# Chunked WKV recurrence: decayed weighted average of values over time

A Trainium2 kernel in Tile, and a series of changes to it. Each change is traced through the code, then its result is given.

The kernel cuts 2048 time steps into 16 chunks of 128, each split into two halves of 64, and handles four batches at a time, which gives 64 work items. For each item PE forms prefix exponents in `X`, the scalar engine takes `ACT.Exp` into the ring `EZR`, and DVE multiplies by the values. For each chunk `sums`, `turn`, the state steps and `turn_back` carry the running state across, and `inject` writes it into the ring by DMA. `den` and `num` then build denominator and numerator in PSUM, and the output is the numerator times a reciprocal taken through `ACT.Ln` and `ACT.Exp`. A list scheduler in Python with modelled costs fixes the order in which steps are emitted, `K` keeps that program order, and dependencies tracked on the tiles supply the semaphores.

## The reference

~~~python
import numpy as np
def setup_inputs():
    batch, seq_len, d_model = (16, 2048, 256)
    return {'w': np.random.randn(d_model).astype(np.float32) * 0.1, 'u': np.random.randn(d_model).astype(np.float32), 'k': np.random.randn(batch, seq_len, d_model).astype(np.float32), 'v': np.random.randn(batch, seq_len, d_model).astype(np.float32)}
def reference(w: np.ndarray, u: np.ndarray, k: np.ndarray, v: np.ndarray) -> np.ndarray:
    batch, seq_len, d_model = k.shape
    output = np.zeros_like(v)
    for b in range(batch):
        aa = np.zeros(d_model, dtype=np.float32)
        bb = np.zeros(d_model, dtype=np.float32)
        pp = np.full(d_model, -1e+38, dtype=np.float32)
        for t in range(seq_len):
            kk = k[b, t, :].copy()
            vv = v[b, t, :].copy()
            ww = u + kk
            qq = np.maximum(pp, ww)
            e1 = np.exp(pp - qq)
            e2 = np.exp(ww - qq)
            output[b, t, :] = (e1 * aa + e2 * vv) / (e1 * bb + e2 + 1e-08)
            ww = pp - w + kk
            qq = np.maximum(ww, kk)
            e1 = np.exp(ww - qq)
            e2 = np.exp(kk - qq)
            aa = e1 * aa + e2 * vv
            bb = e1 * bb + e2
            pp = qq
    return output.astype(np.float32)
import numpy as _np_drawn
_drawn = setup_inputs
def setup_inputs():
    _np_drawn.random.seed(64133007)
    return _drawn()
~~~

## The kernel

This version passes the check below.

~~~python
from contextlib import ExitStack
import concourse.bass as bass
import concourse.tile as tile
from concourse import bass_utils, mybir
from concourse._compat import with_exitstack
F32 = mybir.dt.float32
F32R = mybir.dt.float32r
BF16 = mybir.dt.bfloat16
ALU = mybir.AluOpType
ACT = mybir.ActivationFunctionType
@with_exitstack
def kernel_body(
    ctx: ExitStack,
    tc: tile.TileContext,
    w: bass.AP,
    u: bass.AP,
    k: bass.AP,
    v: bass.AP,
    out: bass.AP,
):
    nc = tc.nc
    K = tc.keep_in_program_order
    PE, DVE, SC, POOL, SP = nc.tensor, nc.vector, nc.scalar, nc.gpsimd, nc.sync
    B, T, Dm = k.shape
    HS = 64
    TC = 2 * HS
    NST = T // TC
    D = 2 * Dm
    NP = 4 * NST
    RING = 12
    LAG = 10
    BYSP = 4
    EARLY = 10
    NK, NV, NVB, NRD, NOT = 8, 8, 2, 2, 3
    RS = 2.0 ** -20
    CAP = 54.0
    BIG = 1e30
    SLOT = 3.9
    LINK = 0.06
    consts = ctx.enter_context(tc.tile_pool(name="consts", bufs=1))
    kpool = ctx.enter_context(tc.tile_pool(name="kpool", bufs=NK))
    vpool = ctx.enter_context(tc.tile_pool(name="vpool", bufs=NV))
    vbpool = ctx.enter_context(tc.tile_pool(name="vbpool", bufs=NVB))
    rpool = ctx.enter_context(tc.tile_pool(name="rpool", bufs=NRD))
    opool = ctx.enter_context(tc.tile_pool(name="opool", bufs=NOT))
    small = ctx.enter_context(tc.tile_pool(name="small", bufs=2))
    psx = ctx.enter_context(tc.tile_pool(name="psx", bufs=1, space=bass.MemoryType.PSUM))
    psn = ctx.enter_context(tc.tile_pool(name="psn", bufs=1, space=bass.MemoryType.PSUM))
    pst = ctx.enter_context(tc.tile_pool(name="pst", bufs=1, space=bass.MemoryType.PSUM))
    pss = ctx.enter_context(tc.tile_pool(name="pss", bufs=1, space=bass.MemoryType.PSUM))
    GE, NE = ALU.is_ge, ALU.not_equal
    def select(ap, cmp, fill, base, cm, pattern):
        K(POOL.affine_select(out=ap, in_=ap, pattern=pattern, compare_op=cmp,
                             fill=fill, base=base, channel_multiplier=cm))
    def matrix(name, dt):
        return consts.tile([128, 128], dt, tag=name, name=name)
    def fill(ap, value):
        K(DVE.memset(ap.bitcast(F32) if ap.dtype == F32R else ap, value))
    def rows_of(x, n):
        c, p = divmod(n, 4)
        return x[4 * p:4 * p + 4, c * TC:(c + 1) * TC, :].rearrange("n t d -> t n d")
    KR, VR, VB = {}, {}, {}
    def load_k(n):
        if n < BYSP:
            KR[n] = vpool.tile([128, 4, Dm], F32, tag="vr", name="kf")
            K(SP.dma_start(out=KR[n], in_=rows_of(k, n)))
        else:
            KR[n] = kpool.tile([128, 4, Dm], F32R, tag="kr", name="kr")
            K(POOL.dma_start(out=KR[n], in_=rows_of(k, n)))
    def load_v(n):
        vr = vpool.tile([128, 4, Dm], F32, tag="vr", name="vr")
        K((SP if n < BYSP else POOL).dma_start(out=vr, in_=rows_of(v, n)))
        VR[n] = vr
    WU = consts.tile([128, 2, Dm], F32R, tag="WU", name="WU")
    def rows_wu(x, g0):
        K(POOL.dma_start(out=WU[g0::32, :, :], in_=bass.AP(
            tensor=x.tensor, offset=x.offset, ap=[[0, (128 - g0 + 31) // 32], [0, 2], list(x.ap[0])])))
    load_k(0)
    rows_wu(w, 0)
    rows_wu(u, 65)
    K(SC.preload_act_table_set("natural_log_exp_and_others"))
    Z = consts.tile([128, D], BF16, tag="Z", name="Z")
    K(DVE.memset(Z, 0.0))
    M1, I1 = matrix("M1", F32), matrix("I1", F32)
    K(DVE.memset(M1, -1.0))
    K(DVE.memset(I1, 0.0))
    idle = pss.tile([128, D], F32, tag="st", name="idle")
    for j in range(10):
        K(PE.matmul(idle, Z[:, 0:128], Z, start=True, stop=True, skip_group_check=True))
    select(M1, GE, 0.0, -1, -1, [[1, 128]])
    select(I1, NE, 1.0, 0, -1, [[1, 128]])
    COf = matrix("COf", F32)
    for h in range(2):
        K(POOL.iota(COf[HS * h:HS * h + HS, :], pattern=[[0, 2], [1, HS]], base=-HS // 2 - h, channel_multiplier=0,
                    allow_small_or_imprecise_dtypes=True))
    for g in (2, 3):
        select(COf, NE, 1.0, -32 * g - 1, 1, [[0, 128]])
    NLE, NLZ, CO = matrix("NLE", F32R), matrix("NLZ", F32R), matrix("CO", F32R)
    K(DVE.tensor_scalar(NLE, M1, 0.5, None, ALU.add))
    for h in range(2):
        fill(NLE[HS * h:HS * h + HS, HS * (1 - h):HS * (2 - h)], 0.0)
    K(DVE.tensor_tensor(NLZ, NLE, I1, ALU.add))
    K(DVE.tensor_copy(CO, COf))
    OH = consts.tile([128, 56], BF16, tag="OH", name="OH")
    fill(OH, 0.0)
    for h in range(2):
        fill(OH[HS * h:HS * h + HS, 22 + h:23 + h], 1.0)
        fill(OH[HS * h:HS * h + 1, 30 + h:31 + h], 1.0)
    Sel = consts.tile([128, 3, 2, 2, 4, 2], F32, tag="Sel", name="Sel")
    fill(Sel, 0.0)
    Lx = matrix("Lx", F32)
    K(POOL.tensor_scalar(Lx, M1, -1.0, None, ALU.mult))
    for h in range(2):
        select(Lx, NE, 1.0, -(HS * h + HS - 1), 1, [[0, 128]])
    SelM = Sel.rearrange("p a h x c i -> p (a h x c i)")
    def make_selector():
        for j, r in ((0, 64), (1, 0), (2, 8)):
            for h in range(2):
                select(Sel[:, j, h], NE, 1.0, -r - h, 1, [[-16, 2], [-2, 4], [-32, 2]])
    mats = {name: matrix(name, BF16) for name in ("Id", "IdN", "L", "LN")}
    def make_matrices():
        for h in range(2):
            fill(Lx[HS * h:HS * h + HS, HS * (1 - h):HS * (2 - h)], 0.0)
        for name, x, s in (("Id", I1, 1.0), ("IdN", I1, RS), ("L", Lx, 1.0), ("LN", Lx, RS)):
            K(DVE.tensor_single_scalar(mats[name], x, s, op=ALU.mult))
    EZR = consts.tile([128, 4, RING, 2, D], BF16, tag="EZR", name="EZR")
    def ez(n):
        return EZR[:, :, n % RING]
    X = psx.tile([128, 2, 2, D], F32, tag="X", name="X")
    def round_k(n):
        kr = kpool.tile([128, 4, Dm], F32R, tag="kr", name="kr")
        K(DVE.tensor_copy(kr, KR[n]))
        KR[n] = kr
    def logs(n, q, a):
        km = KR[n].rearrange("p (i n) d -> p i (n d)", i=2)
        for i in range(2):
            g = 32 * (2 * q + i)
            K(PE.matmul(X[:, a, i, :], CO[g:g + 1 + q, :], WU[g:g + 1 + q].rearrange("p n d -> p (n d)"),
                        start=True, stop=False, tile_position=(g, 0), skip_group_check=True))
        for i in range(2):
            K(PE.matmul(X[:, a, i, :], (NLE, NLZ)[q], km[:, i, :], start=False, stop=True, skip_group_check=True))
    def exps(n, q, a):
        K(SC.activation(ez(n)[:, q], X[:, a], ACT.Exp))
    def cast_v(n):
        vb = vbpool.tile([128, 4, Dm], BF16, tag="vb", name="vb")
        K((DVE if n < EARLY else POOL).tensor_copy(vb, VR.pop(n)))
        VB[n] = vb
    def times_v(n):
        vb = VB.pop(n).rearrange("p (i n) d -> p i (n d)", i=2)
        K(DVE.tensor_mul(ez(n)[:, 2:4], ez(n)[:, 0:2], vb.unsqueeze(1).broadcast_to([128, 2, 2, D])))
    AS, D1, L1, A0, FR, BC, A2 = range(7)
    U_of = [consts.tile([128, 7, 32, 3], F32, tag=f"U{j}", name=f"U{j}") for j in range(2)]
    G_of = [consts.tile([128, 3, 32, 3], F32, tag=f"G{j}", name=f"G{j}") for j in range(2)]
    TB_of = [consts.tile([128, 2, 32, 3], F32, tag=f"TB{j}", name=f"TB{j}") for j in range(2)]
    CB_of = [consts.tile([128, 4, 128], BF16, tag=f"CB{j}", name=f"CB{j}") for j in range(2)]
    AB = consts.tile([128, 2, 32, 3], F32, tag="AB", name="AB")
    st = {}
    def state_start():
        for j in range(2):
            K(POOL.memset(CB_of[j], 0.0))
            K(POOL.memset(U_of[j][:, FR, :, 0:1], -BIG))
            K(POOL.memset(G_of[j][:, :, :, 0:1], 0.0))
        K(POOL.memset(U_of[0][:, D1, :, 0:1], -100.0))
        K(POOL.memset(U_of[0][:, L1, :, 0:1], 0.0))
        K(POOL.memset(TB_of[0][:, :, :, 0:1], 0.0))
    def sums(n):
        c, p = divmod(n, 4)
        if p == 0:
            st[c, "tot"] = pst.tile([128, 256], F32, tag="tot", name="tot")
        t = st[c, "tot"]
        for x in range(2):
            s = 22 - 16 * x - 2 * p
            for j in range(4):
                q, i = divmod(j, 2)
                K(PE.matmul(t[32 * j:32 * j + 32, :], OH[:, s:s + 32], ez(n)[:, 2 * q, i, 256 * x:256 * x + 256],
                            start=p == 0 and x == 0, stop=p == 3 and x == 1,
                            tile_position=(0, 32 * j), skip_group_check=True))
    def copy_sums(c):
        ts = small.tile([128, 256], F32, tag="ts", name="ts")
        K(DVE.tensor_copy(ts, st.pop((c, "tot"))))
        st[c, "ts"] = ts
    def turn(c):
        TS = pss.tile([128, 6, 2, 2, 8], F32, tag="st", name="TS")
        ts = st.pop((c, "ts"))
        for b in range(2):
            K(PE.matmul(TS[:, :, :, b, :], ts[:, 128 * b:128 * b + 128], SelM, start=True, stop=True,
                        skip_group_check=True))
        st[c, "TSp"] = TS
    def copy_turn(c):
        TS = small.tile([128, 6, 32], F32, tag="TS", name="TS")
        K(DVE.tensor_copy(TS, st.pop((c, "TSp")).rearrange("p a x b m -> p a (x b m)")))
        st[c, "TS"] = TS
    def state_logs(c):
        K(SC.activation(U_of[c % 2][:, D1:D1 + 2, :, 1:3],
                        st[c, "TS"][:, 2:6, :].rearrange("p (a h) x -> p a x h", a=2), ACT.Ln))
    def state_frames(c):
        U = U_of[c % 2]
        K(DVE.tensor_tensor(U[:, FR, :, 1:3], U[:, L1, :, 0:2], U[:, L1, :, 1:3], ALU.add))
        flat = [U[:, j].rearrange("p x h -> p (x h)") for j in (AS, FR, D1)]
        K(DVE.tensor_tensor_scan(flat[0], flat[1], flat[2], 0.0, ALU.add, ALU.max))
    def state_offsets(c):
        U = U_of[c % 2]
        K(DVE.tensor_tensor(U[:, BC, :, 1:3], U[:, AS, :, 0:2], U[:, FR, :, 1:3], ALU.add))
        K(DVE.tensor_tensor(U[:, A0, :, 1:3], U[:, AS, :, 1:3], U[:, BC, :, 1:3], ALU.subtract))
        K(DVE.tensor_scalar(U[:, A2, :, 1:3], U[:, BC, :, 1:3], -1.0, -CAP, ALU.mult, ALU.max))
    def state_next(c):
        K(DVE.tensor_copy(U_of[(c + 1) % 2][:, D1:D1 + 2, :, 0], U_of[c % 2][:, AS:L1 + 1:2, :, 2]))
    def state_weights(c):
        K(SC.activation(G_of[c % 2][:, :, :, 1:3], U_of[c % 2][:, 0:7:3, :, 1:3], ACT.Exp, scale=-1.0))
    def state_chain(c):
        G, TB, TS = G_of[c % 2], TB_of[c % 2], st.pop((c, "TS"))
        K(DVE.tensor_mul(TB[:, :, :, 1:3], TS[:, 0:4, :].rearrange("p (a h) x -> p a x h", a=2),
                         G[:, 0, :, 1:3].unsqueeze(1).broadcast_to([128, 2, 32, 2])))
        for a in range(2):
            K(DVE.tensor_tensor_scan(AB[:, a].rearrange("p x h -> p (x h)"), G[:, 1].rearrange("p x h -> p (x h)"),
                                     TB[:, a].rearrange("p x h -> p (x h)"), 0.0, ALU.mult, ALU.add))
    def state_spread(c):
        CB, G = CB_of[c % 2], G_of[c % 2]
        K(DVE.tensor_mul(bass.AP(tensor=CB.tensor, offset=CB.offset, ap=[list(CB.ap[0]), [64, 2], [32, 2], [129, 4], [4, 8]]),
                         AB[:, :, :, 0:2].rearrange("p a (b m) h -> p a h b m", b=4),
                         G[:, 2, :, 1:3].rearrange("p (b m) h -> p h b m", b=4).unsqueeze(1).broadcast_to([128, 2, 2, 4, 8])))
    def state_keep(c):
        K(DVE.tensor_copy(TB_of[(c + 1) % 2][:, :, :, 0], AB[:, :, :, 2]))
    def turn_back(c):
        CT = pss.tile([128, 128], F32, tag="st", name="CT")
        for b in range(4):
            K(PE.matmul(CT, CB_of[c % 2][:, b, :], mats["Id"], start=b == 0, stop=b == 3, skip_group_check=True))
        st[c, "CT"] = CT
    def copy_back(c):
        cb = small.tile([128, 128], BF16, tag="cb", name="cb")
        K(DVE.tensor_copy(cb, st.pop((c, "CT"))))
        st[c, "cb"] = cb
    def inject(c):
        cb = st.pop((c, "cb"))
        r0 = 4 * c % RING
        for q in (1, 0):
            for h in range(2):
                r, x = HS * h + HS - 1, 32 * (2 * q + h)
                K(SP.dma_start(
                    out=EZR[r:r + 1, 2 * (1 - q), r0:r0 + 4, :, :].rearrange("o p i (b x) -> o (p i b) x", b=4),
                    in_=cb[x:x + 32, :]))
    RD, NUM, OT = {}, {}, {}
    def apply(out_tile, n, names, q0):
        for s in range(2):
            for i in range(2):
                for h in range(2):
                    r, o = HS * h, HS * ((h + i) % 2)
                    K(PE.matmul(out_tile[o:o + HS, i, :], mats[names[s]][r:r + HS, r:r + HS],
                                ez(n)[r:r + HS, q0 + s, i, :], start=s == 0, stop=s == 1,
                                tile_position=(r, o), skip_group_check=True))
    def den(n, a):
        apply(X[:, a], n, ("L", "Id"), 0)
    def log_den(n, a):
        rd = rpool.tile([128, 2, D], F32, tag="rd", name="rd")
        K(SC.activation(rd, X[:, a], ACT.Ln, scale=RS))
        RD[n] = rd
    def inverse(n):
        K(SC.activation(RD[n], RD[n], ACT.Exp, scale=-1.0))
    def num(n):
        NUM[n] = psn.tile([128, 2, D], F32, tag="num", name="num")
        apply(NUM[n], n, ("LN", "IdN"), 2)
    def mult(n):
        o = opool.tile([128, 4, Dm], F32, tag="ot", name="ot")
        K(DVE.tensor_mul(o.rearrange("p (i n) d -> p i (n d)", i=2), NUM.pop(n), RD.pop(n)))
        OT[n] = o
    def store(n):
        c, p = divmod(n, 4)
        o = OT.pop(n)
        K(SP.dma_start(out=out[4 * p:4 * p + 2, c * TC:(c + 1) * TC, :].rearrange("n t d -> t n d"), in_=o[:, 0:2, :]))
        for h in range(2):
            t0 = c * TC + HS * (1 - h)
            K(SP.dma_start(out=out[4 * p + 2:4 * p + 4, t0:t0 + HS, :].rearrange("n t d -> t n d"),
                           in_=o[HS * h:HS * h + HS, 2:4, :]))
    ops = {}
    def step(name, eng, cost, fn, args=(), after=(), behind=(), due=0.0, port=False, take=None, give=(), move=None):
        ops[name] = dict(eng=eng, cost=cost, fn=fn, args=args, after=after, behind=behind, due=due, port=port,
                         take=take, give=give, move=move)
    for n in range(NP):
        c = n // 4
        t = SLOT * n
        e = LAG * SLOT
        last = SLOT * (4 * c + 3)
        early = n < BYSP
        q = "SP" if early else "POOL"
        qc = 0.6 if early else 0.85
        if n:
            step(("LK", n), q, qc, load_k, (n,), behind=[("LK", n - 1)], due=t - 14 * SLOT, take=("V", -1 - n) if early else ("K", n), move=0.524)
            step(("LV", n), q, qc, load_v, (n,), behind=[("LV", n - 1)], due=t - 9 * SLOT, take=("V", n), move=0.524)
        else:
            step(("LK", n), "-", 0.0, None, take=("V", -1 - n), move=0.524)
            step(("LV", n), q, qc, load_v, (n,), take=("V", n), move=0.524)
        if early:
            step(("RK", n), "DVE", 0.7, round_k, (n,), [("LK", n)], due=t - 2 * SLOT, port=True, take=("K", n),
                 give=[("V", -1 - n)])
        src = ("RK", n) if early else ("LK", n)
        for j in range(2):
            step(("L", j, n), "PE", 0.8, logs, (n, j), [src], [("L", 1 - j, n - 1 + j)], t - 1.5 * SLOT, take=("X", (j, n)),
                 give=[("K", n)] if j else [])
            step(("X", j, n), "ACT", 0.94, exps, (n, j), [("L", j, n), ("NUM", n - RING), ("S", n - RING)],
                 [("X", 1 - j, n - 1 + j)], t, give=[("X", (j, n))])
        step(("CV", n), "DVE" if n < EARLY else "POOL", 0.7 if n < EARLY else 1.05, cast_v, (n,), [("LV", n)],
             [("CV", n - 1)], t, True, ("VB", n), [("V", n)])
        step(("TV", n), "DVE", 1.25, times_v, (n,), [("X", 1, n), ("CV", n)], [("TV", n - 1)], t + 2 * SLOT, True,
             None, [("VB", n)])
        step(("S", n), "PE", 0.32, sums, (n,), [("TV", n)] + ([("CS", c - 1)] if n % 4 == 0 else []), [("S", n - 1)],
             t + 3 * SLOT)
        if n % 4 == 3:
            chain = (("CS", "DVE", 0.40, copy_sums, ("S", n)), ("TU", "PE", 0.60, turn, ("CS", c), ("BK", c - 1)),
                     ("CT", "DVE", 0.33, copy_turn, ("TU", c)), ("SL", "ACT", 0.30, state_logs, ("CT", c)),
                     ("FR", "DVE", 0.55, state_frames, ("SL", c), ("SN", c - 1)),
                     ("OF", "DVE", 0.50, state_offsets, ("FR", c)), ("SW", "ACT", 0.35, state_weights, ("OF", c)),
                     ("CH", "DVE", 0.95, state_chain, ("SW", c), ("KP", c - 1)),
                     ("SS", "DVE", 0.43, state_spread, ("CH", c)), ("TK", "PE", 0.35, turn_back, ("SS", c)),
                     ("BK", "DVE", 0.29, copy_back, ("TK", c)))
            for name, eng, cost, fn, *after in chain:
                step((name, c), eng, cost, fn, (c,), after, due=last + 1)
            step(("IN", c), "SP", 2.4, inject, (c,), [("BK", c)], due=last - 9, move=0.0)
            if c + 1 < NST:
                step(("SN", c), "DVE", 0.20, state_next, (c,), [("OF", c)], due=last + 2 * SLOT)
                step(("KP", c), "DVE", 0.20, state_keep, (c,), [("CH", c)], due=last + 2 * SLOT)
        step(("DEN", n), "PE", 0.55, den, (n,), [("IN", c)], [("DEN", n - 1)], t + e, take=("X", ("d", n)))
        step(("LN", n), "ACT", 0.95, log_den, (n,), [("DEN", n)], [("INV", n - 1)], t + e, take=("RD", n),
             give=[("X", ("d", n))])
        step(("INV", n), "ACT", 0.95, inverse, (n,), [("LN", n)], due=t + e)
        step(("NUM", n), "PE", 0.55, num, (n,), [("IN", c), ("TV", n)], [("NUM", n - 1)], t + e + 1, take=("N", n))
        step(("MUL", n), "DVE", 1.26, mult, (n,), [("NUM", n), ("INV", n)], [("MUL", n - 1)], t + e + 2, take=("OT", n),
             give=[("N", n), ("RD", n)])
        step(("ST", n), "SP", 1.6, store, (n,), [("MUL", n)], due=t + e + 4, move=0.524)
        step(("SD", n), "-", 0.0, None, after=[("ST", n)], give=[("OT", n)])
    step("sel", "POOL", 3.6, make_selector, due=0)
    step("start", "POOL", 1.6, state_start, due=1)
    step("mats", "DVE", 1.3, make_matrices, due=6 * SLOT)
    for name in ops:
        if name[0] == "TU":
            ops[name]["after"].append("sel")
        elif name[0] in ("SL", "FR"):
            ops[name]["after"].append("start")
        elif name[0] in ("DEN", "NUM", "TK"):
            ops[name]["after"].append("mats")
    free = {"K": NK, "V": NV, "X": 2, "N": 1, "RD": NRD, "OT": NOT, "VB": NVB}
    free = {x: [(0.0, j) for j in range(m)] for x, m in free.items()}
    at = {"POOL": 3.5, "SP": 1.3, "ACT": 5.0, "DVE": 4.5, "PE": 5.6, "-": 0.0}
    need, users = {}, {}
    for name, o in ops.items():
        o["after"] = [(x, 1) for x in o["after"] if x in ops] + [(x, 0) for x in o["behind"] if x in ops]
        need[name] = len(o["after"])
        for x, kind in o["after"]:
            users.setdefault(x, []).append((name, kind))
    ready = {name: 0.0 for name in ops if not need[name]}
    held, port, hbm, out_end = {}, 0.0, 0.0, 0.0
    while ready:
        best = {}
        for name, t in ready.items():
            o = ops[name]
            t = max(t, at[o["eng"]], port if o["port"] else 0.0)
            if o["take"]:
                if not free[o["take"][0]]:
                    continue
                t = max(t, min(free[o["take"][0]])[0])
            best.setdefault(o["eng"], []).append((t, o["due"], name))
        pick = []
        for eng, some in best.items():
            t0 = min(some, key=lambda x: x[0])[0]
            pick.append(min((x for x in some if x[0] <= t0 + 0.2), key=lambda x: x[1]))
        t, _, name = min(pick, key=lambda x: x[:2])
        o = ops[name]
        del ready[name]
        end = t + o["cost"]
        if o["eng"] != "-":
            at[o["eng"]] = end
        if o["port"]:
            port = end
        args = list(o["args"])
        if o["take"]:
            buf = min(free[o["take"][0]])
            free[o["take"][0]].remove(buf)
            held[o["take"]] = buf[1]
            if o["take"][0] == "X":
                args.append(buf[1])
        elif o["give"] and o["give"][0][0] == "X":
            args.append(held[o["give"][0]])
        if name[0] == "LN":
            args.append(held["X", ("d", name[1])])
        done = end + LINK
        if o["move"] is not None:
            rate = 0.35 if end < 36 else 0.40
            if name[0] == "ST":
                out_end = max(out_end, end + 0.3) + o["move"] / rate * (2 if hbm > end else 1)
                hbm += o["move"] / rate
                done = out_end + 1.6
            else:
                hbm = max(hbm, end + 0.3) + o["move"] / rate
                done = max(end + 1.9, hbm + 1.6 if o["move"] else 0.0)
        for x in o["give"]:
            free[x[0]].append((done, held.pop(x)))
        if o["fn"]:
            o["fn"](*args)
        for x, kind in users.get(name, ()):
            need[x] -= 1
            ops[x]["when"] = max(ops[x].get("when", 0.0), done if kind else end)
            if not need[x]:
                ready[x] = ops[x]["when"]
    assert not any(need.values())
_INS = ['w', 'u', 'k', 'v']
_OUTS = [((16, 2048, 256), 'float32')]
def kernel(**inputs):
    import numpy as _np
    import concourse.bacc as _bacc
    import concourse.tile as _tile
    from concourse import mybir as _mybir
    from concourse.bass_utils import run_bass_kernel_spmd as _run
    nc = _bacc.Bacc("TRN2", target_bir_lowering=False, num_devices=1)
    arrays, args = {}, []
    for name in _INS:
        a = _np.ascontiguousarray(inputs[name])
        if a.dtype.kind in "iu":
            a = a.astype(_np.int64)
        arrays[f"in_{name}_dram"] = a
        args.append(nc.dram_tensor(f"in_{name}_dram", a.shape, _mybir.dt.from_np(a.dtype), kind="ExternalInput").ap())
    for i, (shape, dtype) in enumerate(_OUTS):
        dt = _mybir.dt.from_np(_np.dtype(dtype))
        args.append(nc.dram_tensor(f"out_{i}_dram", shape, dt, kind="ExternalOutput").ap())
    with _tile.TileContext(nc) as tc:
        kernel_body(tc, *args)
    r = _run(nc, [arrays], core_ids=[0])
    got = tuple(r.results[0][f"out_{i}_dram"] for i in range(len(_OUTS)))
    return got[0]
~~~

## The check

Each version is built for the chip and then run in the instruction-level simulator with its race detector on. The run must end, and the outputs must be finite and agree with the reference within bounds. A version can fail by a data race (a PSUM bank conflict among them), a semaphore race, a deadlock, NaN or inf, wrong values, a read of memory that it has not written, or a refusal by the build. The simulator fills memory that was never written with NaN and refuses most reads of bytes that still belong to an earlier tile. Tile gives a tile its slot at its first write; tiles of one tag take their slots in the order in which the code first writes them, while other ready work may be reordered; a deadlock over slots is found when the kernel is built.

## Change 1, to the kernel above

~~~diff
--- before.py
+++ after.py
@@ -37,6 +37,7 @@
     BIG = 1e30
     SLOT = 3.9
     LINK = 0.06
+    SPARE = 0.25
     consts = ctx.enter_context(tc.tile_pool(name="consts", bufs=1))
     kpool = ctx.enter_context(tc.tile_pool(name="kpool", bufs=NK))
     vpool = ctx.enter_context(tc.tile_pool(name="vpool", bufs=NV))
@@ -84,9 +85,11 @@
     M1, I1 = matrix("M1", F32), matrix("I1", F32)
     K(DVE.memset(M1, -1.0))
     K(DVE.memset(I1, 0.0))
-    idle = pss.tile([128, D], F32, tag="st", name="idle")
-    for j in range(10):
-        K(PE.matmul(idle, Z[:, 0:128], Z, start=True, stop=True, skip_group_check=True))
+    TOT = pst.tile([128, 2, 256], F32, tag="tot", name="TOT")
+    def zeros(m):
+        for j in range(m):
+            K(PE.matmul(TOT[:, 1, :], Z[:, 0:128], Z[:, 0:256], start=True, stop=True, skip_group_check=True))
+    zeros(20)
     select(M1, GE, 0.0, -1, -1, [[1, 128]])
     select(I1, NE, 1.0, 0, -1, [[1, 128]])
     COf = matrix("COf", F32)
@@ -165,9 +168,7 @@
         K(POOL.memset(TB_of[0][:, :, :, 0:1], 0.0))
     def sums(n):
         c, p = divmod(n, 4)
-        if p == 0:
-            st[c, "tot"] = pst.tile([128, 256], F32, tag="tot", name="tot")
-        t = st[c, "tot"]
+        t = TOT[:, 0, :]
         for x in range(2):
             s = 22 - 16 * x - 2 * p
             for j in range(4):
@@ -177,7 +178,7 @@
                             tile_position=(0, 32 * j), skip_group_check=True))
     def copy_sums(c):
         ts = small.tile([128, 256], F32, tag="ts", name="ts")
-        K(DVE.tensor_copy(ts, st.pop((c, "tot"))))
+        K(DVE.tensor_copy(ts, TOT[:, 0, :]))
         st[c, "ts"] = ts
     def turn(c):
         TS = pss.tile([128, 6, 2, 2, 8], F32, tag="st", name="TS")
@@ -347,6 +348,7 @@
         for x, kind in o["after"]:
             users.setdefault(x, []).append((name, kind))
     ready = {name: 0.0 for name in ops if not need[name]}
+    pe = at["PE"]
     held, port, hbm, out_end = {}, 0.0, 0.0, 0.0
     while ready:
         best = {}
@@ -370,6 +372,9 @@
             at[o["eng"]] = end
         if o["port"]:
             port = end
+        if o["eng"] == "PE":
+            zeros(int((t - pe - SPARE) / 0.11) if t > pe + SPARE else 0)
+            pe = end
         args = list(o["args"])
         if o["take"]:
             buf = min(free[o["take"][0]])
~~~

This change replaces the `idle` and per-chunk `tot` tiles with one tile `TOT`, whose second half takes zero matmuls at the start and, at 0.11 per matmul, in modelled PE gaps. Two things are to be checked: whether the partial sums that `sums` builds in `TOT[:, 0, :]` survive every `zeros` call issued between them, and whether `copy_sums` reads `TOT[:, 0, :]` before the next chunk overwrites it.

`TOT` holds 2 × 256 fp32 per partition, 2 KiB, so both halves lie in one PSUM bank. `sums` has `start=p == 0 and x == 0`, so the matmuls for p = 1, 2, 3 must add. Each `zeros` matmul writes 128 partitions with `start=True`. The Trainium skill's page "PSUM — Partial Sum Buffer" states that this clears the written-bits of the whole bank in every quadrant written, and that the next matmul without it overwrites.

In the loop's own times `("S", 2)` leaves PE at 17.70, and the next PE step, `("L", 0, 6)`, waits for its load until 18.77. That gap emits int(0.82 / 0.11) = 7 zero matmuls before `("S", 3)`. This step then overwrites all 32 rows of each quadrant, and its `OH` slices are nonzero only in the rows for p = 3. The rows for p = 0, 1, 2 become zero.

`("CS", c)` follows `("S", 4c + 3)`, and `("S", 4c + 4)` lists `("CS", c)`, so the copy is ordered. It carries the zeros into `TS`, where `state_logs` takes `ACT.Ln` of zero.

Verdict: it produces NaN or inf.

Result: the version produced NaN or inf.

~~~text
NonfiniteError: dt.float32@TS_397_set+64:[[192, 128], [64, 2], [1, 32], [32, 2]]_acted has 12288 nonfinite elements, 75%
~~~

## Change 2, to the kernel above

~~~diff
--- before.py
+++ after.py
@@ -37,6 +37,7 @@
     BIG = 1e30
     SLOT = 3.9
     LINK = 0.06
+    SPARE = 0.25
     consts = ctx.enter_context(tc.tile_pool(name="consts", bufs=1))
     kpool = ctx.enter_context(tc.tile_pool(name="kpool", bufs=NK))
     vpool = ctx.enter_context(tc.tile_pool(name="vpool", bufs=NV))
@@ -84,9 +85,11 @@
     M1, I1 = matrix("M1", F32), matrix("I1", F32)
     K(DVE.memset(M1, -1.0))
     K(DVE.memset(I1, 0.0))
-    idle = pss.tile([128, D], F32, tag="st", name="idle")
-    for j in range(10):
-        K(PE.matmul(idle, Z[:, 0:128], Z, start=True, stop=True, skip_group_check=True))
+    TOT = pst.tile([128, 2, 256], F32, tag="tot", name="TOT")
+    def zeros(m):
+        for j in range(m):
+            K(PE.matmul(TOT[:, 1, :], Z[:, 0:128], Z[:, 0:256], start=True, stop=True, skip_group_check=True))
+    zeros(20)
     select(M1, GE, 0.0, -1, -1, [[1, 128]])
     select(I1, NE, 1.0, 0, -1, [[1, 128]])
     COf = matrix("COf", F32)
@@ -165,9 +168,7 @@
         K(POOL.memset(TB_of[0][:, :, :, 0:1], 0.0))
     def sums(n):
         c, p = divmod(n, 4)
-        if p == 0:
-            st[c, "tot"] = pst.tile([128, 256], F32, tag="tot", name="tot")
-        t = st[c, "tot"]
+        t = TOT[:, 0, :]
         for x in range(2):
             s = 22 - 16 * x - 2 * p
             for j in range(4):
@@ -177,7 +178,7 @@
                             tile_position=(0, 32 * j), skip_group_check=True))
     def copy_sums(c):
         ts = small.tile([128, 256], F32, tag="ts", name="ts")
-        K(DVE.tensor_copy(ts, st.pop((c, "tot"))))
+        K(DVE.tensor_copy(ts, TOT[:, 0, :]))
         st[c, "ts"] = ts
     def turn(c):
         TS = pss.tile([128, 6, 2, 2, 8], F32, tag="st", name="TS")
@@ -347,6 +348,7 @@
         for x, kind in o["after"]:
             users.setdefault(x, []).append((name, kind))
     ready = {name: 0.0 for name in ops if not need[name]}
+    pe = at["PE"]
     held, port, hbm, out_end = {}, 0.0, 0.0, 0.0
     while ready:
         best = {}
@@ -370,6 +372,9 @@
             at[o["eng"]] = end
         if o["port"]:
             port = end
+        if o["eng"] == "PE":
+            zeros(int((t - pe - SPARE) / 0.085) if t > pe + SPARE else 0)
+            pe = end
         args = list(o["args"])
         if o["take"]:
             buf = min(free[o["take"][0]])
~~~

This change keeps the sums and the filler matmuls in two halves of one tile `TOT`, and fills modelled PE gaps with one zero matmul per 0.085. Two things are to be checked: whether each `copy_sums` is ordered between its own chunk's last `sums` and the next chunk's first, and whether `start=True` in `zeros` leaves the accumulation open in `TOT[:, 0, :]` intact.

`("CS", c)` has `("S", n)` with n = 4c + 3 in its `after`, and `("S", 4c + 4)` has `("CS", c)` in its own. All three touch `TOT[:, 0, :]`, so the copy stands between the two chunks.

Per chunk and quadrant `sums` issues eight matmuls of 32 rows, each nonzero in four rows, and only the one with p = 0, x = 0 has `start=True`. The halves of `TOT` are 1 KiB each and share a 2 KiB bank. By the Trainium skill's page "PSUM — Partial Sum Buffer", a start matmul clears the bits of the whole bank over the quadrants it writes, whichever columns it writes. `zeros` writes all four quadrants.

The model leaves PE idle from 17.70, the end of `("S", 2)`, until 18.77, when `("L", 0, 6)` has its load, so int(0.82 / 0.085) = 9 zero matmuls are emitted there. `("S", 3)` finds the bits clear: x = 0 replaces the sums and x = 1 adds. Of 32 rows per quadrant 24 are now zero. `copy_sums` and `turn` bring them to `TS`, and `state_logs` takes `ACT.Ln` of zero.

Verdict: it produces NaN or inf.

Result: the version produced NaN or inf.

~~~text
NonfiniteError: dt.float32@TS_399_set+64:[[192, 128], [64, 2], [1, 32], [32, 2]]_acted has 12288 nonfinite elements, 75%
~~~

## Change 3, to the kernel above

~~~diff
--- before.py
+++ after.py
@@ -84,9 +84,12 @@
     M1, I1 = matrix("M1", F32), matrix("I1", F32)
     K(DVE.memset(M1, -1.0))
     K(DVE.memset(I1, 0.0))
-    idle = pss.tile([128, D], F32, tag="st", name="idle")
-    for j in range(10):
-        K(PE.matmul(idle, Z[:, 0:128], Z, start=True, stop=True, skip_group_check=True))
+    TOT = pst.tile([128, 256], F32, tag="tot", name="TOT")
+    TURN = pss.tile([128, 512], F32, tag="turn", name="TURN")
+    def zeros(m):
+        for j in range(m):
+            K(PE.matmul(TURN[:, 320:512], Z[:, 0:128], Z[:, 0:192], start=True, stop=True, skip_group_check=True))
+    zeros(26)
     select(M1, GE, 0.0, -1, -1, [[1, 128]])
     select(I1, NE, 1.0, 0, -1, [[1, 128]])
     COf = matrix("COf", F32)
~~~

This change replaces the `idle` warm-up with 26 zero matmuls into a new tile `TURN` and declares `TOT`, while `sums`, `turn` and `turn_back` keep allocating their own tiles. Two things are to be checked: whether the unwritten `TOT` leaves the single `tot` slot available to `sums`, and whether the tags `turn` and `st` of `pss` fit in PSUM's eight banks together with `psx`, `psn` and `pst`.

`TOT` is a tile of tag `tot` in `pst`, which has `bufs=1`, and no line writes or reads it. A tile takes its slot at its first write, so `TOT` takes none. The tiles that `sums` allocates have the same 256 fp32 per partition, and they follow one another because `("S", 4c + 4)` lists `("CS", c)`. The tag needs one slot, padded to one bank, and that place holds.

`psx` holds `X`, 2 × 2 × 512 fp32, 8 KiB per partition, which is four banks. `psn` holds `num`, 2 × 512 fp32, two banks. With the one bank of `pst`, seven of eight are taken.

`pss` now carries two tags. `TURN` has tag `turn` with 512 fp32, 2 KiB, one bank. `turn` and `turn_back` still allocate `TS` with 192 and `CT` with 128 fp32 under tag `st`, and that slot is padded to another bank. Without `offset=`, only tiles of the same tag share slots, so `pss` asks for two banks, 4 KiB per partition, where one is left. The allocation of `pss` cannot be made.

Verdict: the build refuses it.

Result: the version was refused by the build.

~~~text
ValueError: Not enough space for pool "pss" with 4 kb per partition, max_allocated=0 in MemoryType.PSUM. There was 1 banks left
  Pool allocated at kernel.py:50
  line 427, in kernel: kernel_body(tc, *args)
~~~

## Change 4, to the kernel above

~~~diff
--- before.py
+++ after.py
@@ -84,9 +84,11 @@
     M1, I1 = matrix("M1", F32), matrix("I1", F32)
     K(DVE.memset(M1, -1.0))
     K(DVE.memset(I1, 0.0))
-    idle = pss.tile([128, D], F32, tag="st", name="idle")
-    for j in range(10):
-        K(PE.matmul(idle, Z[:, 0:128], Z, start=True, stop=True, skip_group_check=True))
+    TOT = pst.tile([128, 2, 256], F32, tag="tot", name="TOT")
+    def zeros(m):
+        for j in range(m):
+            K(PE.matmul(TOT[:, 1, :], Z[:, 0:128], Z[:, 0:256], start=True, stop=True, skip_group_check=True))
+    zeros(20)
     select(M1, GE, 0.0, -1, -1, [[1, 128]])
     select(I1, NE, 1.0, 0, -1, [[1, 128]])
     COf = matrix("COf", F32)
~~~

This change moves the warm-up from `idle` in `pss` to 20 zero matmuls into half of a new tile `TOT` in `pst`, while `sums` still allocates its own `tot` tiles. Two things are to be checked: whether `TOT` gives up the single `tot` slot before the first `sums` writes its tile, and whether the differently shaped tiles under that tag fit one bank within PSUM's total.

`pst` has `bufs=1`, and `TOT` and the tiles of `sums` carry the tag `tot`. `zeros(20)` is the only call of `zeros`, it stands before the scheduling loop, and nothing reads `TOT`. Its last accessor is the twentieth matmul, so its release waits on PE work emitted before every `sums`. The first `sums` tile can then take the slot. The next one is first written by `("S", 4)`, which lists `("CS", 0)`, so the reader of the earlier tile is emitted first and no circle arises. Stale bits in the bank do no harm: each quadrant begins with `start=p == 0 and x == 0`, and the matmuls write all 128 × 256 elements that `copy_sums` reads.

`TOT` takes 2 × 256 fp32, 2 KiB per partition, and the `sums` tile takes 1 KiB. The slot is sized to the larger, exactly one bank. `psx` uses four banks, `psn` two and `pst` one. Without `idle`, tag `st` in `pss` holds only `TS` and `CT`, of 768 and 512 bytes, one bank after padding. The total is eight.

Verdict: it passes the check.

Result: the version passed the check.
